# Split the upper half of the output projection by column half, prefetch one expert weight piece earlier, and reorder the last residual tiles and router steps on the tensor and vector engines

A Trainium2 kernel in raw Bass, reviewed for correctness before it was run.

## The reference

~~~python
import math
import jax, jax.numpy as jnp
from jax import lax
import numpy as np
D_MODEL = 1024
BATCH = 1
SEQ = 512
DEPTH = 1
D_MIX = D_MODEL
D_POOL = D_MIX // 2
POOL_WINDOWS = (2, 4, 8, 16)
N_POOL_GROUPS = len(POOL_WINDOWS)
POOL_GROUP = D_POOL // N_POOL_GROUPS
D_SSM = D_MIX - D_POOL
SSM_GROUP = 16
N_SSM_GROUPS = D_SSM // SSM_GROUP
SSM_STATE = 64
N_DIR = 2
DT_MIN = 0.001
DT_MAX = 0.1
N_EXPERT_GROUPS = 4
EXPERTS_PER_GROUP = 8
TOP_K_IN_GROUP = 2
D_EXPERT = D_MODEL // 4
D_PLE = 256
RMS_EPS = 1e-6
kernel_name = 'hymba_pool_s5_hmoe_block'
F32 = jnp.float32
def rmsnorm(x, g):
    xf = x.astype(F32)
    y = xf * lax.rsqrt(jnp.mean(xf * xf, axis=-1, keepdims=True) + RMS_EPS)
    return (y * g.astype(F32)).astype(x.dtype)
def centred_window_mean(x, w):
    s = x.shape[1]
    xf = x.astype(F32)
    cs = jnp.concatenate([jnp.zeros_like(xf[:, :1]), jnp.cumsum(xf, axis=1)], axis=1)
    t = jnp.arange(s)
    lo = jnp.clip(t - w // 2, 0, s)
    hi = jnp.clip(t - w // 2 + w, 0, s)
    total = jnp.take(cs, hi, axis=1) - jnp.take(cs, lo, axis=1)
    return total / (hi - lo).astype(F32)[None, :, None]
def pool_mixer(u, pool_w, pool_scale):
    outs = []
    for gi, w in enumerate(POOL_WINDOWS):
        ug = u[..., gi * POOL_GROUP:(gi + 1) * POOL_GROUP]
        diff = (centred_window_mean(ug, w) - ug.astype(F32)).astype(u.dtype)
        outs.append(diff @ pool_w[gi])
    return jnp.concatenate(outs, axis=-1) * pool_scale
def ssm_scan_direction(u_c, lam_bar, b_bar, c):
    bu = jnp.einsum('bsgc,gnc->bsgn', u_c, b_bar)
    a = jnp.broadcast_to(lam_bar, bu.shape)
    def combine(left, right):
        a_l, b_l = left
        a_r, b_r = right
        return a_l * a_r, a_r * b_l + b_r
    _, states = lax.associative_scan(combine, (a, bu), axis=1)
    return jnp.einsum('bsgn,gcn->bsgc', states, c).real
def ssm_mixer(u, a_re, a_im, log_dt, b_re, b_im, c_re, c_im, d, glu_w, glu_b):
    bsz, s, _ = u.shape
    uf = u.astype(F32)
    u_c = uf.reshape(bsz, s, N_SSM_GROUPS, SSM_GROUP).astype(jnp.complex64)
    y = uf * d.astype(F32)
    for di in range(N_DIR):
        lam = lax.complex(a_re[di].astype(F32), a_im[di].astype(F32))
        dt = jnp.exp(log_dt[di].astype(F32))[:, None]
        lam_bar = jnp.exp(lam * dt)
        b_bar = ((lam_bar - 1.0) / lam)[..., None] * lax.complex(b_re[di].astype(F32), b_im[di].astype(F32))
        c = lax.complex(c_re[di].astype(F32), c_im[di].astype(F32))
        if di == 0:
            yd = ssm_scan_direction(u_c, lam_bar, b_bar, c)
        else:
            yd = jnp.flip(ssm_scan_direction(jnp.flip(u_c, axis=1), lam_bar, b_bar, c), axis=1)
        y = y + yd.reshape(bsz, s, D_SSM)
    z = jax.nn.gelu(y)
    gate = jax.nn.sigmoid(z @ glu_w.astype(F32) + glu_b.astype(F32))
    return (z * gate).astype(u.dtype)
def hierarchical_moe(v, grp_w, grp_b, exp_w, exp_b, w_gate, w_up, w_down):
    bsz, s, dm = v.shape
    t = v.reshape(-1, dm)
    tf = t.astype(F32)
    grp_prob = jax.nn.softmax(tf @ grp_w.astype(F32) + grp_b.astype(F32), axis=-1)
    grp_p, grp_idx = lax.top_k(grp_prob, 1)
    exp_logits = jnp.einsum('td,gde->tge', tf, exp_w.astype(F32)) + exp_b.astype(F32)
    sel_logits = jnp.take_along_axis(exp_logits, grp_idx[:, :, None], axis=1)[:, 0]
    exp_prob = jax.nn.softmax(sel_logits, axis=-1)
    top_w, top_idx = lax.top_k(exp_prob, TOP_K_IN_GROUP)
    top_w = top_w / jnp.sum(top_w, axis=-1, keepdims=True)
    exp_comb = jnp.sum(jax.nn.one_hot(top_idx, EXPERTS_PER_GROUP, dtype=F32) * top_w[..., None], axis=1)
    combine = jax.nn.one_hot(grp_idx[:, 0], N_EXPERT_GROUPS, dtype=F32)[:, :, None] * (grp_p * exp_comb)[:, None, :]
    out = jnp.zeros((t.shape[0], dm), F32)
    for g in range(N_EXPERT_GROUPS):
        hg = jax.nn.silu(jnp.einsum('td,edf->tef', t, w_gate[g])) * jnp.einsum('td,edf->tef', t, w_up[g])
        hg = hg * combine[:, g, :, None].astype(hg.dtype)
        out = out + jnp.einsum('tef,efd->td', hg, w_down[g]).astype(F32)
    return out.astype(v.dtype).reshape(bsz, s, dm)
def setup_inputs(seed: int = 0) -> dict:
    key = jax.random.key(seed)
    ks = jax.random.split(key, 32)
    L = DEPTH
    G, N, C = N_SSM_GROUPS, SSM_STATE, SSM_GROUP
    GE, E, F = N_EXPERT_GROUPS, EXPERTS_PER_GROUP, D_EXPERT
    nrm = lambda k, shape, scale: jax.random.normal(k, shape, F32) * scale
    a_im_base = jnp.pi * jnp.arange(N, dtype=F32)
    return {
        'x': jax.random.normal(ks[0], (BATCH, SEQ, D_MODEL), F32),
        'p': jax.random.normal(ks[1], (DEPTH, BATCH, SEQ, D_PLE), F32),
        'g_mix': 1.0 + nrm(ks[2], (L, D_MODEL), 0.05),
        'w_in': nrm(ks[3], (L, D_MODEL, D_MIX), D_MODEL ** -0.5),
        'pool_w': nrm(ks[4], (L, N_POOL_GROUPS, POOL_GROUP, POOL_GROUP), POOL_GROUP ** -0.5),
        'pool_scale': 1.0 + nrm(ks[5], (L, D_POOL), 0.05),
        'ssm_a_re': -0.5 + nrm(ks[6], (L, N_DIR, G, N), 0.01),
        'ssm_a_im': a_im_base + nrm(ks[7], (L, N_DIR, G, N), 0.01),
        'ssm_log_dt': jax.random.uniform(ks[8], (L, N_DIR, G), F32, math.log(DT_MIN), math.log(DT_MAX)),
        'ssm_b_re': nrm(ks[9], (L, N_DIR, G, N, C), (2 * C) ** -0.5),
        'ssm_b_im': nrm(ks[10], (L, N_DIR, G, N, C), (2 * C) ** -0.5),
        'ssm_c_re': nrm(ks[11], (L, N_DIR, G, C, N), 0.5),
        'ssm_c_im': nrm(ks[12], (L, N_DIR, G, C, N), 0.5),
        'ssm_d': nrm(ks[13], (L, D_SSM), 1.0),
        'glu_w': nrm(ks[14], (L, D_SSM, D_SSM), D_SSM ** -0.5),
        'glu_b': nrm(ks[15], (L, D_SSM), 0.02),
        'w_out': nrm(ks[16], (L, D_MIX, D_MODEL), D_MIX ** -0.5),
        'g_ffn': 1.0 + nrm(ks[17], (L, D_MODEL), 0.05),
        'router_grp_w': nrm(ks[18], (L, D_MODEL, GE), D_MODEL ** -0.5),
        'router_grp_b': nrm(ks[19], (L, GE), 0.01),
        'router_exp_w': nrm(ks[20], (L, GE, D_MODEL, E), D_MODEL ** -0.5),
        'router_exp_b': nrm(ks[21], (L, GE, E), 0.01),
        'exp_w_gate': nrm(ks[22], (L, GE, E, D_MODEL, F), D_MODEL ** -0.5),
        'exp_w_up': nrm(ks[23], (L, GE, E, D_MODEL, F), D_MODEL ** -0.5),
        'exp_w_down': nrm(ks[24], (L, GE, E, F, D_MODEL), F ** -0.5),
        'g_ple': 1.0 + nrm(ks[25], (L, D_MODEL), 0.05),
        'ple_gate_w': nrm(ks[26], (L, D_MODEL, D_MODEL), D_MODEL ** -0.5),
        'ple_gate_b': nrm(ks[27], (L, D_MODEL), 0.02),
        'ple_proj_w': nrm(ks[28], (L, D_PLE, D_MODEL), D_PLE ** -0.5),
        'g_final': 1.0 + nrm(ks[29], (D_MODEL,), 0.05),
    }
def reference(x, p, g_mix, w_in, pool_w, pool_scale, ssm_a_re, ssm_a_im, ssm_log_dt,
              ssm_b_re, ssm_b_im, ssm_c_re, ssm_c_im, ssm_d, glu_w, glu_b, w_out,
              g_ffn, router_grp_w, router_grp_b, router_exp_w, router_exp_b,
              exp_w_gate, exp_w_up, exp_w_down, g_ple, ple_gate_w, ple_gate_b,
              ple_proj_w, g_final):
    h = x
    for i in range(DEPTH):
        u = rmsnorm(h, g_mix[i])
        z = u @ w_in[i]
        a = pool_mixer(z[..., :D_POOL], pool_w[i], pool_scale[i])
        s = ssm_mixer(z[..., D_POOL:], ssm_a_re[i], ssm_a_im[i], ssm_log_dt[i],
                      ssm_b_re[i], ssm_b_im[i], ssm_c_re[i], ssm_c_im[i], ssm_d[i],
                      glu_w[i], glu_b[i])
        h = h + jnp.concatenate([a, s], axis=-1) @ w_out[i]
        h = h + hierarchical_moe(rmsnorm(h, g_ffn[i]), router_grp_w[i], router_grp_b[i],
                                 router_exp_w[i], router_exp_b[i], exp_w_gate[i],
                                 exp_w_up[i], exp_w_down[i])
        gate = jax.nn.sigmoid(rmsnorm(h, g_ple[i]) @ ple_gate_w[i] + ple_gate_b[i])
        h = h + gate * (p[i] @ ple_proj_w[i])
    return rmsnorm(h, g_final)
_drawn_inputs = setup_inputs
def setup_inputs(seed=0):
    import zlib
    import numpy as np
    out = dict(_drawn_inputs(seed))
    spreads = {}
    factors = {'ssm_a_re': 200.0,
     'glu_b': 17.111,
     'router_grp_b': 6.151,
     'router_exp_b': 5.533,
     'g_ple': 7.125,
     'ple_gate_b': 44.974,
     'ssm_a_im': 2.733,
     'ssm_b_re': 2.979,
     'ssm_b_im': 2.879,
     'ssm_c_im': 2.823}
    for name, (base, spread) in spreads.items():
        noise = np.random.default_rng([zlib.crc32(name.encode()), seed]).standard_normal(out[name].shape)
        drawn = base * np.exp(spread * noise) if base else spread * noise
        out[name] = __import__('jax').numpy.asarray(drawn.astype(out[name].dtype))
    for name, factor in factors.items():
        out[name] = (out[name] * factor).astype(out[name].dtype)
    return out
~~~

## The kernel before

This version passed the check below.

Parts that the change does not touch are left out, as marked.

~~~python
from contextlib import ExitStack
import concourse.bass as bass
import numpy as np
from concourse import mybir
ALU = mybir.AluOpType
ACT = mybir.ActivationFunctionType
AX = mybir.AxisListType
F32 = mybir.dt.float32
I32 = mybir.dt.int32
P = 128
T = 512
DM = 1024
NT = T // P
KC = DM // P
DP = 512
WINDOWS = (2, 4, 8, 16)
PAD = 8
PW_ = T + 2 * PAD
G = 32
CH = 16
NS = 64
L = 8
NCH = T // L
GB = 8
NB = G // GB
NG = 4
NEG = 8
NE = NG * NEG
DE = 256
DPLE = 256
EPS = 1e-6
CAP = 64
ROUNDS = T // CAP
PIECE = 2048
NPIECE = 22
LOADS = 8
YBUF = 3
XBUF = 2
TWO_PI = 6.283185307179586
PI_LO = 3.1415925
# ... lines 41 to 43 left out
ROUND = 12582912.0
EMPTY = 2 * T
def constants():
# ... lines 47 to 58 left out
    pair = (2 * (np.arange(NT)[None, :, None] * P + np.arange(P)[:, None, None])
            + np.arange(2)[None, None, :]).reshape(P, 2 * NT).astype(np.float32)
    half = (np.arange(P) // CAP).astype(np.float32)[:, None]
    place = np.broadcast_to((np.arange(P) % CAP).astype(np.float32), (P, P))
    return np.ascontiguousarray(np.concatenate([ident, tri, ones, edge, number, lower, pair, half, place], 1),
                                np.float32)
C_ID, C_TRI, C_ONE, C_EDGE, C_NUM, C_LOW, C_PAIR, C_HALF, C_PLACE, C_END = (
# ... lines 66 to 85 left out
def build(nc, A, out):
    ctx = ExitStack()
    with ctx:
        def sb(name, width, dt=F32):
            return ctx.enter_context(nc.sbuf_tensor(name, [P, width], dt))
        def sem(name):
            return ctx.enter_context(nc.semaphore(name))
        def scratch(name, shape, dt=F32):
            return nc.dram_tensor(name, shape, dt, kind="Internal").ap()
        ALL = (0, P)
        FWD, BWD = (0, NS), (NS, P)
        ring = sb("ring", 12 * PIECE)
        h = sb("h", NT * DM)
        big = sb("big", KC * DM)
        ut = sb("ut", KC * T)
        moe = sb("moe", 6144)
# ... lines 102 to 118 left out
        bank = [ctx.enter_context(nc.psum_tensor(f"bank{k}", [P, 512], F32)) for k in range(8)]
        V_MIX, V_FFN, V_PLE, V_POOL, V_D, V_GLU, V_FB = 0, 8, 36, 24, 28, 32, 44
# ... lines 121 to 124 left out
        R_CW, R_CWN = 0, 4608
        R_U = 9216
        R_BB, R_BBI = R_U + 2048, R_U + 2048 + 528
        R_CL = R_BB + 1056
        R_W = R_CL + 1024
        R_T = R_W + 2048
        R_X = R_T + 4096
        R_CRAW = R_CW
        R_K = R_W
        R_PW = R_T
        R_PC = R_PW + 18 * G
        R_CS, R_CD = R_PC + 27 * G, R_PC + 27 * G + 512
        R_TMP = R_CD + 512
        R_GLU = R_T
        R_Y = R_U
        R_YC = R_X
        R_ZG = R_X + 2048
        R_LAM = R_X
        R_BRAW = R_X + 2560
        assert R_TMP + 1152 <= R_X and R_X + 65 * 64 <= 12 * PIECE
        B_KB, KB = 0, 48
        M_WT, M_XO, M_XN = 0, 0, 0
        M_PT, M_PW = 4096, 4096 + 2 * PW_
        M_XT, M_SG, M_HT, M_Y, M_XG = 0, 2048, 2304, 2560, 4096
        Z_SSM, Z_POOL = 0, NB * T
        Q = {"oh": M_XG, "X1": M_XT + DM, "X30": M_XT + DM, "X31": M_XT + DM + NT * P}
# ... lines 151 to 169 left out
        ld_x = [sem(f"ld_x{t}") for t in range(NT)]
        ld_wout0, ld_wlow, ld_wout1, ld_glu, ld_ppw, ld_wple, ld_fin = (
            sem(n) for n in ("ld_wout0", "ld_wlow", "ld_wout1", "ld_glu", "ld_ppw", "ld_wple", "ld_fin"))
        gu_ready = [sem(f"gu_ready{k}") for k in range(LOADS)]
        down_ready = [sem(f"down_ready{k}") for k in range(LOADS)]
# ... lines 175 to 194 left out
        scan_a, scan_b, xo_fwd, xo_bwd, y_ps, y_even, y_odd, yt_ps = (
            sem(n) for n in ("scan_a", "scan_b", "xo_fwd", "xo_bwd", "y_ps", "y_even", "y_odd", "yt_ps"))
        yd_done, zg_done, glu_ps, gate_done, cat_done, wo1_ps, h_done = (
            sem(n) for n in ("yd_done", "zg_done", "glu_ps", "gate_done", "cat_done", "wo1_ps", "h_done"))
        v_done, log_ps, logit_sb = sem("v_done"), sem("log_ps"), sem("logit_sb")
        v_stored = sem("v_stored")
# ... lines 201 to 217 left out
        B_PIN, B_TMP, B_WT = 2, 3, 4
        E_BANK = (6, 6, 6, 4)
        PS_A2, PS_T1, PS_T2 = 0, 4 * G, 6 * G
        K_BANK = (2, 1, 6, 7, 4, 5)
        Y_BANK, A_BANK, P_BANK = (0, 1, 2, 4), (5, 6, 7), (2, 4, 2, 4)
        YT_BANK, G_BANK = (3, 0, 5, 1), (2, 4, 7, 6)
        XO_CUT = (0, 12, 24, 36, 48, 58, NCH)
        ZP_ORDER, M_ORDER = (3, 2, 1, 0), (0, 2, 1, 3)
# ... lines 226 to 228 left out
        PP_BANK = (0, 6)
        P_ROWS, P_PROJ = 19, (21, 23, 25, 27)
        H_BANK = (0, 2, 4, 2)
        ROOT3 = tuple(NT + t + 1 for t in range(NT))
        ROOT4 = tuple(2 * NT + t + 1 for t in range(NT))
        SPOT, AFTER = list(range(NPIECE)), [None] * NPIECE
# ... lines 235 to 239 left out
        def place(p):
            i = SPOT[p]
            return ((ring, i * PIECE) if i < 12 else (big, (i - 12) * PIECE) if i < 16 else
                    (zbuf, (i - 16) * PIECE) if i < 18 else (h, (i - 18) * PIECE) if i < 20 else (ut, (i - 20) * PIECE))
        E_RN, E_SG, E_O = 2 * PIECE, 4 * PIECE, 2 * PIECE
        E_PPW, E_PIN, E_PPT = 10 * PIECE, 11 * PIECE, 11 * PIECE + NT * DPLE
        NA = NT - 1
        E_WPLE = (8 * PIECE, 0)
        O_SLOT, O_Y = 3 * PIECE, (NE - 3) % YBUF
        E_S = E_PIN
        M_GF, M_BP = 4096, 5120
# ... lines 251 to 264 left out
        def load_piece(eng, e, k, to, done):
            w = (wg_d, wu_d, wd_d)[k]
            eng.dma_start(at(to[0], ALL, to[1], [[1, PIECE]]),
                          w[e].rearrange("(p j) f -> p (j f)", p=P)).then_inc(done, 16)
        def weights(eng, p):
            e, k = p // 3, p % 3
            load_piece(eng, e, k, place(p), gu_ready[e % LOADS] if k < 2 else down_ready[e % LOADS])
        @block.sync
        def _(sp):
# ... lines 274 to 277 left out
            for j, done in ((0, ld_win0), (KC // 2, ld_winb)):
                sp.dma_start(at(big, ALL, j * DP, [[DP, KC // 2], [1, DP]]),
                             dr(A["w_in"], DP + j * P * DM, [[DM, P], [P * DM, KC // 2], [1, DP]])).then_inc(done, 16)
            for n, name in enumerate(("ssm_b_re", "ssm_b_im")):
# ... lines 282 to 295 left out
            sp.dma_start(at(vrow, (20, 28), 0, [[1, P]]), dr(A["g_ffn"], 0, [[P, KC], [1, P]])).then_inc(ld_vec, 16)
            sp.dma_start(at(big, ALL, KC * DP, [[DP, KC], [1, DP]]),
                         dr(A["w_in"], 0, [[DM, P], [P * DM, KC], [1, DP]])).then_inc(ld_win1, 16)
            sp.wait_ge(turned_ps, KC)
# ... lines 300 to 308 left out
                         ).then_inc(ld_poolw, 16)
            sp.dma_start(at(rbias, ALL, NG, [[1, NE]]), dr(A["router_exp_b"], 0, [[0, P], [1, NE]])
                         ).then_inc(ld_poolw, 16)
            for m in range(NB):
                sp.wait_ge(zs_done, m + 1)
                for g in range(GB):
                    sp.dma_start(dr(z_d, (m * GB + g) * NCH, [[G * NCH, CH], [CH * G * NCH, L], [1, NCH]]),
                                 at(zbuf, (CH * g, CH * g + CH), Z_SSM + m * T, [[NCH, L], [1, NCH]])
                                 ).then_inc(zs_stored, 16)
                sp.wait_ge(zs_stored, 16 * GB * (m + 1))
                sp.dma_start(at(ring, ALL, R_U + m * T, [[1, T]]),
                             dr(z_d, m * T, [[G * NCH, P], [1, T]])).then_inc(u_ready[m], 16)
            sp.wait_ge(k_ps, 6)
            for c, done in ((2, ld_wout0), (0, ld_wlow)):
                sp.dma_start(at(big, ALL, c * DM, [[DM, 2], [1, DM]]),
                             dr(A["w_out"], c * P * DM, [[DM, P], [P * DM, 2], [1, DM]])).then_inc(done, 16)
            sp.wait_ge(k_done, 6)
            for hh in range(2):
                for row, slot, lag, n in ((0, 1, 8, 7), (CH, 2, 0, 7), (2 * CH, 0, 7, 1)):
                    p0 = hh * NS + row
                    sp.dma_start(dr(k_d, hh * 16 * CH * 15 * CH + lag * CH,
                                    [[15 * CH, CH], [CH * 15 * CH, 16], [1, n * CH]]),
                                 at(ring, (p0, p0 + CH), R_K + slot * CH, [[9 * CH, 16], [1, n * CH]])
                                 ).then_inc(k_stored, 16)
            sp.wait_ge(k_stored, 16 * 6)
            sp.wait_ge(cw_built, NB)
            for s in range(L):
                sp.dma_start(at(ring, (CH * s, CH * s + CH), R_T, [[P, G], [1, P]]),
                             dr(k_d, (L - 1 - s) * CH, [[15 * CH, CH], [CH * 15 * CH, G], [1, P]])
                             ).then_inc(toep_ready, 16)
            sp.wait_ge(zp_ps, NB)
            sp.dma_start(at(big, ALL, 4 * DM, [[DM, 4], [1, DM]]),
                         dr(A["w_out"], 4 * P * DM, [[DM, P], [P * DM, 4], [1, DM]])).then_inc(ld_wout1, 16)
            sp.wait_ge(tu_done, 1)
            sp.dma_start(at(ring, ALL, R_GLU, [[DP, 4], [1, DP]]),
                         dr(A["glu_w"], 0, [[DP, P], [P * DP, 4], [1, DP]])).then_inc(ld_glu, 16)
            sp.wait_ge(y_ps, NB)
            for p in range(4):
                weights(sp, p)
            sp.wait_ge(yt_ps, NB)
            for p in range(4, 6):
                weights(sp, p)
            sp.wait_ge(wo0_ps, 2 * NT)
            for p in (12, 13, 20):
                weights(sp, p)
            sp.wait_ge(cat_done, NB)
            for p in range(6, 12):
                weights(sp, p)
            sp.wait_ge(wo1_ps, 2 * NT)
            for p in (14, 15, 21):
                weights(sp, p)
            sp.wait_ge(turned_ps, KC + 1 + NT)
            sp.wait_ge(h_stored, 16 * NT)
            sp.wait_ge(v_done, NT)
            for p in (18, 19):
                weights(sp, p)
            sp.wait_ge(v_stored, 16 * NT)
            sp.wait_ge(xT_ps, 2)
            for p in (16, 17):
                weights(sp, p)
            for p in range(NPIECE, 3 * NE):
                e, k = AFTER[p] // 3, AFTER[p] % 3
                if AFTER[p] == 34:
                    sp.wait_ge(dn_ps, 11)
                    sp.wait_ge(gu_ps, 12)
                    sp.dma_start(at(ring, ALL, E_PIN, [[DPLE, NT], [1, DPLE]]),
                                 dr(A["p"], 0, [[DPLE, P], [P * DPLE, NT], [1, DPLE]])).then_inc(ld_ppw, 16)
                    sp.dma_start(at(ring, ALL, E_PPW, [[DM, 2], [1, DM]]),
                                 dr(A["ple_proj_w"], 0, [[DM, P], [P * DM, 2], [1, DM]])).then_inc(ld_ppw, 16)
                sp.wait_ge(gu_ps if k < 2 else dn_ps, e + 1)
                weights(sp, p)
            with sp.If(most(sp) > CAP):
                with sp.Fori(1, ROUNDS) as r:
                    with sp.Fori(0, NE) as e0:
                        e = sp.snap(e0 + 0)
                        turn = sp.snap((r - 1) * NE + e0 + 1)
                        sp.wait_ge(o_turn, turn)
                        for k in range(3):
                            load_piece(sp, e, k, (ring, O_SLOT + k * PIECE), o_w)
                sp.wait_ge(o_w, 48 * NE * (ROUNDS - 1))
                sp.wait_ge(dn_ps, NE * ROUNDS)
            with sp.Else():
                pass
            def load_gate(half, first, n, done):
                sp.dma_start(at(ring, ALL, E_WPLE[half] + first * 512, [[512, n], [1, 512]]),
                             dr(A["ple_gate_w"], first * P * DM + half * 512, [[DM, P], [P * DM, n], [1, 512]])
                             ).then_inc(done, 16)
            def load_pairs(t):
                sp.dma_start(at(big, ALL, t * 2 * DM, [[1, 2 * DM]]),
                             dr(pairs_d, t * P * 2 * DM, [[2 * DM, P], [1, 2 * DM]])).then_inc(ld_pairs[t], 16)
            sp.wait_ge(gu_ps, NE - 5)
# ... lines 400 to 428 left out
        def _(act):
# ... lines 430 to 539 left out
            for k in range(6):
                n = 3 * 9 * CH if k < 5 else 9 * CH
                act.wait_ge(k_ps, k + 1)
                copy(at(ring, ALL, R_K + k * 27 * CH, [[1, n]]), bank[K_BANK[k]][:, 0:n], k_done)
# ... lines 544 to 698 left out
        def _(dve):
# ... lines 700 to 760 left out
            for lo, n in ((1, 1), (1, 2), (1, 4)):
# ... lines 762 to 775 left out
                if n < 4:
                    own.do(ins)
                else:
                    ins.then_inc(pow_done, 1)
            dve.wait_ge(pow_done, 1)
# ... lines 781 to 834 left out
            bb = [[R_BBI - R_BB, 2], [CH, G], [1, CH]]
            own.do(dve.memset(at(big, FWD, B_KB + CH, kb), 0.0))
            own.do(dve.memset(at(big, BWD, B_KB, kb), 0.0))
            own.settle()
            own.do(dve.tensor_copy(at(big, FWD, B_KB, kb), at(ring, FWD, R_BB, bb)))
            own.do(dve.tensor_copy(at(big, BWD, B_KB + CH, kb), at(ring, BWD, R_BB, bb)))
            own.settle()
            dve.tensor_copy(at(big, ALL, B_KB + 2 * CH, kb), grid(R_BB, bb)).then_inc(kb_done, 1)
            e_out(2)
            e_out(3)
# ... lines 845 to 872 left out
            for m in range(NB):
                dve.wait_ge(gate_done, m + 1)
                tt(at(ut, ALL, (4 + m) * T, [[1, L], [L, NCH]]), at(ring, ALL, R_ZG + m * T, [[NCH, L], [1, NCH]]),
                   at(ring, ALL, R_YC + m * T, [[NCH, L], [1, NCH]]), ALU.mult).then_inc(cat_done, 1)
            def residual(n):
                dve.wait_ge(wo1_ps, n + 1)
                hv = at(h, ALL, n * 512, [[1, 512]])
                tt(hv, bank[n][:, :], hv, ALU.add).then_inc(h_done, 1)
            def norm(t):
                inverse(S_RS2 + t, 1, NT + 1 + t)
            def turned(t):
                least(dve, log_ps, t - 1)
                for n in range(2):
                    dve.wait_ge(turned_ps, KC + 1 + (t if t < NA else NA + n))
                    tt(at(moe, ALL, M_XG + t % 2 * DM + n * 512, [[P, 4], [1, P]]),
                       at(bank[H_BANK[t] + n], ALL, 0, [[P, 4], [1, P]]),
                       at(vec, ALL, V_FB + 4 * n, [[1, 4], [0, P]]), ALU.mult).then_inc(ut_done, 1)
            def logits(t):
                dve.wait_ge(log_ps, t + 1)
                dve.scalar_tensor_tensor(at(logit, ALL, t * 36, [[1, 36]]), bank[H_BANK[t]][:, 0:36],
                                         at(small, ALL, S_RS2 + t, [[1, 1]]), rbias[:, :], ALU.mult, ALU.add
                                         ).then_inc(logit_sb, 1)
            def qv(name, dims, off=0):
                return at(moe, ALL, Q[name] + off, dims)
            def cv(off, dims):
                return at(cst, ALL, off, dims)
            def peak(o, i, op=ALU.max):
                seq(dve.tensor_reduce(o, i, AX.X, op))
            def pick(o, a, b, c, op0, op1):
                return dve.scalar_tensor_tensor(o, a, b, c, op0, op1)
            dve.wait_ge(wo0_done, 2 * NT)
            dve.wait_ge(ld_poolw, 16 * 8)
            for n in range(4):
                residual(n)
            norm(0)
            turned(0)
            residual(4)
            residual(5)
            norm(1)
            turned(1)
            logits(0)
            turned(2)
            norm(2)
            logits(1)
            logits(2)
            one, four, eight = [[1, NA]], [[4, NA], [1, 4]], [[NEG, NA], [1, NEG]]
            tge = [[NE, NA], [NEG, NG], [1, NEG]]
            dve.wait_ge(logit_sb, NA)
            peak(qv("gm", one), at(logit, ALL, 0, [[36, NA], [1, 4]]))
            seq(tt(qv("d4", four), at(logit, ALL, 0, [[36, NA], [1, 4]]), qv("gm", [[1, NA], [0, 4]]), ALU.subtract))
            seq(pick(qv("g1", four), qv("d4", four), 0.0, cv(C_LOW, [[0, NA], [1, 4]]), ALU.is_equal, ALU.mult))
            peak(qv("g2", one), qv("g1", four))
            seq(tt(qv("goh", four), qv("g1", four), qv("g2", [[1, NA], [0, 4]]), ALU.is_equal))
            seq(tt(qv("pr", tge), qv("goh", [[4, NA], [1, 4], [0, NEG]]), at(logit, ALL, 4, [[36, NA], [NEG, NG], [1, NEG]]),
                   ALU.mult))
            peak(qv("sel", eight), qv("pr", [[NE, NA], [1, NEG], [NEG, NG]]), ALU.add)
            def first_best(src, best, a, b, hot):
                peak(qv(best, one), qv(src, eight))
                seq(tt(qv(a, eight), qv(src, eight), qv(best, [[1, NA], [0, NEG]]), ALU.is_equal))
                seq(tt(qv(a, eight), qv(a, eight), cv(C_LOW, [[0, NA], [1, NEG]]), ALU.mult))
                peak(qv(b, one), qv(a, eight))
                seq(tt(qv(hot, eight), qv(a, eight), qv(b, [[1, NA], [0, NEG]]), ALU.is_equal))
            first_best("sel", "m1", "q1", "q2", "oh1")
            residual(6)
            seq(pick(qv("s2", eight), qv("oh1", eight), -3.0e38, qv("sel", eight), ALU.mult, ALU.add))
            first_best("s2", "m2", "q3", "q4", "oh2")
            own.do(dve.memset(qv("px", [[1, NE]]), 0.0))
            for k in (1, 2):
                own.do(tt(qv(f"M{k}", tge), qv("goh", [[4, NA], [1, 4], [0, NEG]]),
                          qv(f"oh{k}", [[NEG, NA], [0, NG], [1, NEG]]), ALU.mult))
            own.settle()
            seq(tt(qv("MS", [[1, NA * NE]]), qv("M1", [[1, NA * NE]]), qv("M2", [[1, NA * NE]]), ALU.add))
            for t in range(NA):
                ins = tt(qv("px", [[1, NE]], (t + 1) * NE), qv("px", [[1, NE]], t * NE), qv("MS", [[1, NE]], t * NE),
                         ALU.add)
                if t < NA - 1:
                    seq(ins)
                else:
                    ins.then_inc(mask_done, 1)
            def first_pair(t0, n):
                dve.wait_ge(rank_ps, 1 if t0 == 0 else 2)
                seq(pick(qv("rk", [[2, n], [1, 2]], 2 * t0), at(bank[5], ALL, t0 * NE, [[NE, n], [1, 2]]), 1.0,
                         qv("MS", [[NE, n], [1, 2]], t0 * NE), ALU.add, ALU.mult))
                pick(qv("X1", [[P, n], [CAP, 2], [1, CAP]], t0 * P), cv(C_PLACE, [[0, n], [CAP, 2], [1, CAP]]), 1.0,
                     qv("rk", [[2, n], [1, 2], [0, CAP]], 2 * t0), ALU.add, ALU.is_equal).then_inc(x1_done, 1)
            dve.wait_ge(half_in, 1)
            dve.tensor_scalar(at(small, ALL, S_HALF, [[1, 1]]), at(small, ALL, S_HALF, [[1, 1]]), 1.0 / DM, EPS, ALU.mult,
                              ALU.add).then_inc(half_root, 1)
            residual(7)
            turned(NA)
            first_pair(0, NA)
            norm(NA)
            logits(NA)
            def last(name, dims, width):
                return qv(name, dims, NA * width)
# ... lines 968 to 1109 left out
            def combine(t):
# ... lines 1111 to 1113 left out
                for n in range(2):
                    hv = at(h, ALL, t * DM + n * 512, [[1, 512]])
                    for k, col in enumerate((S_W1, S_W2)):
                        dve.scalar_tensor_tensor(hv, at(big, ALL, t * 2 * DM + k * DM + n * 512, [[1, 512]]),
                                                 at(small, ALL, col + t, [[1, 1]]), hv, ALU.mult, ALU.add
                                                 ).then_inc(comb, 1)
# ... lines 1120 to 1155 left out
            for t in range(NT - 1):
# ... lines 1157 to 1160 left out
                if t == 0:
                    combine(NT - 1)
                    inverse(S_RS3 + NT - 1, 1, NT + ROOT3[NT - 1])
                else:
                    final(t - 1)
            gate(2 * NT - 2)
# ... lines 1167 to 1332 left out
        def _(pe):
# ... lines 1334 to 1337 left out
            def win(m, dst, col, between=None):
                order = (1, 3, 5, 7, 0, 2, 4, 6)
                for j in order:
                    if between and j == order[4]:
                        between()
                    last = mm(bank[dst][:, :], at(big, ALL, col + j * DP + m * P, [[1, P]]),
                              at(ut, ALL, j * T, [[1, T]]), j == order[0], j == order[-1])
                return last
# ... lines 1346 to 1367 left out
            for j in range(KC):
# ... lines 1369 to 1371 left out
                if j == KC // 2 + 1:
                    lam_turned()
                last = mm(bank[0][:, :], at(big, ALL, j * DP, [[1, P]]), at(ut, ALL, j * T, [[1, T]]),
                          j == 0, j == KC - 1)
            last.then_inc(win_ps, 1)
# ... lines 1377 to 1386 left out
            def z_pool(i, between=None):
                pe.wait_ge(ld_win1, 16)
                if i < 2:
                    pe.wait_ge(zs_done, i + 3)
                else:
                    pe.wait_ge(zp_done, i - 1)
                if i == 3:
# ... lines 1394 to 1425 left out
            w_rows(3, 0)
            z_pool(1, lambda: w_rows(3, 1))
            end_states(2)
            end_states(3)
            z_pool(2)
            pe.wait_ge(e_done, 4 * NB)
            pe.wait_ge(cw_built, NB)
            pe.wait_ge(kb_done, 1)
            pe.wait_ge(zp_done, 2)
            for pos in range(16):
                dst, col = bank[K_BANK[pos // 3]], pos % 3 * 9 * CH
                for hh in range(2):
                    g = hh * 16 + pos
                    for k, c_off in enumerate((R_CW, R_CWN)):
                        last = mm(dst[hh * NS:(hh + 1) * NS, col:col + 9 * CH],
                                  at(big, ALL, B_KB + (k * G + g) * KB, [[1, NS]]),
                                  rv(c_off + g * 9 * CH, 9 * CH), k == 0, k == 1)
                if pos % 3 == 2 or pos == 15:
                    last.then_inc(k_ps, 1)
            z_pool(3)
            def pool_out(i):
                m = ZP_ORDER[i]
                pe.wait_ge(diff_done, i + 1)
                least(pe, a_done, i - 1)
                mm(bank[P_BANK[i]][:, :], at(moe, ALL, M_PW + m * P, [[1, P]]),
                   at(zbuf, ALL, Z_POOL + m * PW_ + PAD, [[1, T]]), True, True).then_inc(a_ps, 1)
            def wout(n, dst, chunks):
                t, half = n // 2, n % 2
                for c in chunks:
                    if n == 0 and c >= 4:
                        pe.wait_ge(cat_done, c - 3)
                    last = mm(bank[dst][:, :], at(ut, ALL, c * T + t * P, [[1, P]]),
                              at(big, ALL, c * DM + half * 512, [[1, 512]]), c == chunks[0], c == chunks[-1])
                return last
            def wout0(n):
                least(pe, wo0_sb, n - 2)
                wout(n, A_BANK[n % 3], (3, 2, 1, 0)).then_inc(wo0_ps, 1)
            def wout0_part(n, chunks):
                t, half = n // 2, n % 2
                for c in chunks:
                    got = mm(bank[A_BANK[n]][:, :], at(ut, ALL, c * T + t * P, [[1, P]]),
                             at(big, ALL, c * DM + half * 512, [[1, 512]]), c == 3, c == 0, True)
                return got
            pe.wait_ge(ld_poolw, 16 * 8)
            pe.wait_ge(k_done, 6)
            pool_out(0)
            pool_out(1)
            pe.wait_ge(ld_wout0, 16)
            pe.wait_ge(a_done, 2)
            wout0_part(0, (3, 2))
            pool_out(2)
            wout0_part(1, (3, 2))
            pool_out(3)
            wout0_part(2, (3, 2))
            pe.wait_ge(ld_wlow, 16)
            pe.wait_ge(a_done, 4)
            for n in range(3):
                wout0_part(n, (1, 0)).then_inc(wo0_ps, 1)
            for n in range(3, 7):
                wout0(n)
            pe.wait_ge(toep_ready, 16 * L)
            pe.wait_ge(zp_done, 4)
            def chunk_rows(b, hh):
                return bank[Y_BANK[b]][hh * NS:(hh + 1) * NS, :]
# ... lines 1490 to 1503 left out
                                      rv(c_off + g * 9 * CH + CH, P), False, k == 3 and ri == 1, True)
                last.then_inc(y_ps, 1)
            def y_turned(m):
                hh, half = m // 2, m % 2
                pe.wait_ge(y_even, half + 1)
                pe.wait_ge(y_odd, half + 1)
                parts = (hh * NS, (hh + 1) * NS)
                for s in range(L):
                    last = pe.transpose(bank[YT_BANK[m]][:, s * NCH:(s + 1) * NCH],
                                        at(ring, parts, R_Y + half * 2 * T + s * P, [[1, P]]),
                                        at(cst, parts, C_ID + hh * NS, [[1, NS]]))
                last.then_inc(yt_ps, 1)
            pe.wait_ge(xo_fwd, len(XO_CUT) - 1)
            pe.wait_ge(xo_bwd, len(XO_CUT) - 1)
            for b in range(NB):
                y_rows(b)
            pe.wait_ge(wo0_sb, 7)
            y_turned(0)
            y_turned(2)
            wout0(7)
            y_turned(1)
            y_turned(3)
            pe.wait_ge(ld_glu, 16)
            pe.wait_ge(wo0_sb, 8)
            for m in range(NB):
                for i, c in enumerate(M_ORDER):
                    if m == 0:
                        pe.wait_ge(zg_done, i + 1)
                    last = mm(bank[G_BANK[m]][:, :], rv(R_GLU + c * DP + m * P, P), rv(R_ZG + c * T, T),
                              i == 0, i == NB - 1)
                last.then_inc(glu_ps, 1)
            pe.wait_ge(ld_wout1, 16)
            def turned(t):
                for n in range(2):
                    pe.wait_ge(h_done, 2 * (t + 1) if t < NA else 2 * t + n + 1)
                    for j in range(4 * n, 4 * n + 4):
                        rows = pe.transpose(bank[H_BANK[t] + n][:, (j % 4) * P:(j % 4 + 1) * P],
                                            at(h, ALL, t * DM + j * P, [[1, P]]), ident)
                    if t == NA:
                        rows.then_inc(turned_ps, 1)
                        if n == 0:
                            rank(0)
                if t < NA:
                    rows.then_inc(turned_ps, 1)
            def logits(t):
                for j in range(KC):
                    if j % 4 == 0:
                        pe.wait_ge(ut_done, KC + 2 * (t + 1) if t < NA or j else KC + 2 * t + 1)
                    got = mm(bank[H_BANK[t]][:, 0:36], at(moe, ALL, M_XG + t % 2 * DM + j * P, [[1, P]]),
                             at(rw, ALL, j * 36, [[1, 36]]), j == 0, j == KC - 1)
                got.then_inc(log_ps, 1)
            def rank(part):
                pe.wait_ge(mask_done, part + 1)
                if part == 0:
                    mm(bank[5][:, 0:NA * NE], at(cst, ALL, C_TRI, [[1, P]]), at(moe, ALL, Q["MS"], [[1, NA * NE]]),
                       True, False, True)
                    mm(bank[5][:, 0:NT * NE], at(cst, ALL, C_ONE, [[1, P]]), at(moe, ALL, Q["px"], [[1, NT * NE]]),
                       False, False, True)
                    got = mm(bank[5][:, NT * NE:(NT + 1) * NE], at(cst, ALL, C_ONE, [[1, P]]),
                             at(moe, ALL, Q["px"] + NA * NE, [[1, NE]]), False, False, True)
                else:
                    mm(bank[5][:, NA * NE:NT * NE], at(cst, ALL, C_TRI, [[1, P]]), at(moe, ALL, Q["MS"] + NA * NE, [[1, NE]]),
                       False, False, True)
                    got = mm(bank[5][:, NT * NE:(NT + 1) * NE], at(cst, ALL, C_ONE, [[1, P]]),
                             at(moe, ALL, Q["MS"] + NA * NE, [[1, NE]]), False, True, True)
                got.then_inc(rank_ps, 1)
            def picked(t):
                pe.wait_ge(x1_done, 1 if t < NA else 2)
                pe.wait_ge(v_done, t + 1)
                for j in range(KC):
                    got = mm(bank[j // 4 * 6][:, (j % 4) * P:(j % 4 + 1) * P], at(zbuf, ALL, t * DM + j * P, [[1, P]]),
                             at(moe, ALL, Q["X1"] + t * P, [[1, P]]), t == 0 and j % 4 == 0, t == NA, True)
                    if t == NA and j % 4 == 3:
                        got.then_inc(xT_ps, 1)
            def wout1(n):
                wout(n, n, range(4, 8)).then_inc(wo1_ps, 1)
            for n in range(4):
                wout1(n)
            turned(0)
            wout1(4)
            wout1(5)
            turned(1)
            logits(0)
            turned(2)
            logits(1)
            logits(2)
            wout1(6)
            wout1(7)
            turned(NA)
            logits(NA)
            picked(0)
            picked(1)
            rank(1)
            picked(2)
            picked(NA)
            def table():
                pe.wait_ge(place_done, 1)
                for n in range(2 * NT):
                    got = mm(bank[6][:, 0:NE], at(moe, ALL, Q["oh"] + n * P, [[1, P]]),
                             at(moe, ALL, Q["rh"] + n * NE, [[1, NE]]), n == 0, n == 2 * NT - 1)
                got.then_inc(tbl_ps, 1)
            def p_rows():
                pe.wait_ge(ld_ppw, 32)
                pe.wait_ge(xT_sb, P_ROWS + 3)
                for k in range(NT):
                    for j in range(2):
                        rows = pe.transpose(bank[PP_BANK[j]][:, k * P:(k + 1) * P], rv(E_PIN + k * DPLE + j * P, P), ident)
                rows.then_inc(ppt_ps, 1)
            def proj(e, n):
                t, half = n // 2, n % 2
                pe.wait_ge(ppt_sb, 4)
                pe.wait_ge(xT_sb, e + 3)
                for j in range(2):
                    got = mm(bank[PP_BANK[n % 2]][:, :], rv(E_PPT + j * T + t * P, P),
                             rv(E_PPW + j * DM + half * 512, 512), j == 0, j == 1)
                got.then_inc(pp_ps, 1)
            def slots(x):
                pe.wait_ge(x1_done, 4 if x == NE - 1 else 3)
                for t in range(NT):
                    got = pe.transpose(bank[7 if x == NE - 1 else 1][:, t * P:(t + 1) * P], at(moe, ALL, Q[f"X{x}"] + t * P, [[1, P]]), ident)
                got.then_inc(ppt_ps, 1)
            def combined(t):
                for n in range(2):
                    parts = (n * CAP, (n + 1) * CAP)
                    for x in (NE - 2, NE - 1):
                        turned = (at(ring, parts, E_S + t * P, [[1, P]]) if x == NE - 1 else
                                  at(small, parts, S_S30 + t * P, [[1, P]]) if t < 2 else at(rw, parts, (t - 2) * P, [[1, P]]))
                        got = mm(bank[2 * t + n][:, :], turned, at(moe, parts, M_Y + x % YBUF * 512, [[1, 512]]),
                                 x == NE - 2, x == NE - 1, True)
# ... lines 1633 to 1703 left out
            with pe.If(most(pe) > CAP):
                with pe.Fori(1, ROUNDS) as r:
                    with pe.Fori(0, NE) as e:
# ... lines 1707 to 1715 left out
                        pe.wait_ge(o_w, dma48)
                        gate_up(0, 0, (ring, O_SLOT), (ring, O_SLOT + PIECE), 1).then_inc(gu_ps, 1)
                        pe.wait_ge(hg_sb, h_count)
                        h_rows().then_inc(hT_ps, 1)
                        pe.wait_ge(hT_sb, count)
                        down(0, (ring, O_SLOT + 2 * PIECE), 4).then_inc(dn_ps, 1)
                pe.wait_ge(dn_sb, NE * ROUNDS)
            with pe.Else():
# ... lines 1724 to 1728 left out
            def gate(n):
                t, half = n // 2, n % 2
                for j in range(KC):
                    if j % 4 == 0:
                        pe.wait_ge(ut_done, KC + 2 * NT + 2 * t + 1 + j // 4)
                    last = mm(bank[n][:, :], at(ut, ALL, j * T + t * P, [[1, P]]), rv(E_WPLE[half] + j * 512, 512),
                              j == 0, j == KC - 1)
                last.then_inc(gate_ps, 1)
# ... lines 1737 to 1751 left out
_INS = ["x", "p", "g_mix", "w_in", "pool_w", "pool_scale", "ssm_a_re", "ssm_a_im", "ssm_log_dt", "ssm_b_re",
        "ssm_b_im", "ssm_c_re", "ssm_c_im", "ssm_d", "glu_w", "glu_b", "w_out", "g_ffn", "router_grp_w",
        "router_grp_b", "router_exp_w", "router_exp_b", "exp_w_gate", "exp_w_up", "exp_w_down", "g_ple",
        "ple_gate_w", "ple_gate_b", "ple_proj_w", "g_final"]
def kernel(**inputs):
# ... lines 1757 to 1762 left out
    for name, value in given.items():
        a = np.ascontiguousarray(value)
        arrays[f"in_{name}_dram"] = a
        aps[name] = nc.dram_tensor(f"in_{name}_dram", a.shape, mybir.dt.from_np(a.dtype), kind="ExternalInput").ap()
    out = nc.dram_tensor("out_0_dram", (1, T, DM), F32, kind="ExternalOutput").ap()
# ... lines 1768 to 1771 left out
~~~

## The change

The upper four row chunks of `w_out` are stored in `big` one column half after the other, so each half fills exactly one 2048-column expert piece. The seventh output tile, the last user of the first half, moves ahead of the router work of tiles 1 and 2. Expert piece 14 can then be loaded after seven output tiles instead of eight. The matching residual add moves up on the vector engine, which shortens the path to the last tile's norm, transposes and routing.

~~~diff
--- before.py
+++ after.py
@@ -336,10 +336,12 @@
                 sp.dma_start(at(ring, (CH * s, CH * s + CH), R_T, [[P, G], [1, P]]),
                              dr(k_d, (L - 1 - s) * CH, [[15 * CH, CH], [CH * 15 * CH, G], [1, P]])
                              ).then_inc(toep_ready, 16)
             sp.wait_ge(zp_ps, NB)
-            sp.dma_start(at(big, ALL, 4 * DM, [[DM, 4], [1, DM]]),
-                         dr(A["w_out"], 4 * P * DM, [[DM, P], [P * DM, 4], [1, DM]])).then_inc(ld_wout1, 16)
+            for half in range(2):
+                sp.dma_start(at(big, ALL, 4 * DM + half * PIECE, [[512, 4], [1, 512]]),
+                             dr(A["w_out"], 4 * P * DM + half * 512, [[DM, P], [P * DM, 4], [1, 512]])
+                             ).then_inc(ld_wout1, 16)
             sp.wait_ge(tu_done, 1)
             sp.dma_start(at(ring, ALL, R_GLU, [[DP, 4], [1, DP]]),
                          dr(A["glu_w"], 0, [[DP, P], [P * DP, 4], [1, DP]])).then_inc(ld_glu, 16)
             sp.wait_ge(y_ps, NB)
@@ -353,10 +355,12 @@
                 weights(sp, p)
             sp.wait_ge(cat_done, NB)
             for p in range(6, 12):
                 weights(sp, p)
+            sp.wait_ge(wo1_ps, 2 * NT - 1)
+            weights(sp, 14)
             sp.wait_ge(wo1_ps, 2 * NT)
-            for p in (14, 15, 21):
+            for p in (15, 21):
                 weights(sp, p)
             sp.wait_ge(turned_ps, KC + 1 + NT)
             sp.wait_ge(h_stored, 16 * NT)
             sp.wait_ge(v_done, NT)
@@ -910,8 +914,9 @@
             residual(5)
             norm(1)
             turned(1)
             logits(0)
+            residual(6)
             turned(2)
             norm(2)
             logits(1)
             logits(2)
@@ -932,9 +937,8 @@
                 seq(tt(qv(a, eight), qv(a, eight), cv(C_LOW, [[0, NA], [1, NEG]]), ALU.mult))
                 peak(qv(b, one), qv(a, eight))
                 seq(tt(qv(hot, eight), qv(a, eight), qv(b, [[1, NA], [0, NEG]]), ALU.is_equal))
             first_best("sel", "m1", "q1", "q2", "oh1")
-            residual(6)
             seq(pick(qv("s2", eight), qv("oh1", eight), -3.0e38, qv("sel", eight), ALU.mult, ALU.add))
             first_best("s2", "m2", "q3", "q4", "oh2")
             own.do(dve.memset(qv("px", [[1, NE]]), 0.0))
             for k in (1, 2):
@@ -1453,10 +1457,11 @@
                 t, half = n // 2, n % 2
                 for c in chunks:
                     if n == 0 and c >= 4:
                         pe.wait_ge(cat_done, c - 3)
+                    w = c * DM + half * 512 if c < 4 else 4 * DM + half * PIECE + (c - 4) * 512
                     last = mm(bank[dst][:, :], at(ut, ALL, c * T + t * P, [[1, P]]),
-                              at(big, ALL, c * DM + half * 512, [[1, 512]]), c == chunks[0], c == chunks[-1])
+                              at(big, ALL, w, [[1, 512]]), c == chunks[0], c == chunks[-1])
                 return last
             def wout0(n):
                 least(pe, wo0_sb, n - 2)
                 wout(n, A_BANK[n % 3], (3, 2, 1, 0)).then_inc(wo0_ps, 1)
@@ -1531,9 +1536,9 @@
                         pe.wait_ge(zg_done, i + 1)
                     last = mm(bank[G_BANK[m]][:, :], rv(R_GLU + c * DP + m * P, P), rv(R_ZG + c * T, T),
                               i == 0, i == NB - 1)
                 last.then_inc(glu_ps, 1)
-            pe.wait_ge(ld_wout1, 16)
+            pe.wait_ge(ld_wout1, 32)
             def turned(t):
                 for n in range(2):
                     pe.wait_ge(h_done, 2 * (t + 1) if t < NA else 2 * t + n + 1)
                     for j in range(4 * n, 4 * n + 4):
@@ -1583,12 +1588,12 @@
             wout1(4)
             wout1(5)
             turned(1)
             logits(0)
+            wout1(6)
             turned(2)
             logits(1)
             logits(2)
-            wout1(6)
             wout1(7)
             turned(NA)
             logits(NA)
             picked(0)
~~~

## The check

The check is the build for the chip, then a run in the instruction-level simulator with its race detector on. The run must end, and the outputs must be finite and agree with the reference within bounds. The ways it can end:

A. it passes
B. a data race: two accesses to the same memory (SBUF, PSUM or DRAM) that nothing orders, a PSUM bank conflict among them
C. a semaphore race: a wait that different increments can meet, or an increment or clear that is not ordered with a wait and can change what the wait sees
D. deadlock or hang: instructions wait on each other for ever, whether the build finds the cycle, the simulator stops, or the run times out
E. NaN or inf turns up in an output or on the way
F. wrong values: finite, but they differ from the reference by more than the check allows
G. a read of memory that was never written or still holds another tile's data, or an access out of bounds
H. the build refuses the kernel: no space, an operand or instruction that the hardware rules do not allow, or a check of the builder such as low-precision accumulation
I. the chip stops the program with an error

## The review, before the run

**Layout of `w_out` in `big`.** The DMA writes `4 * DM + half * PIECE` with `[[512, 4], [1, 512]]`, from row `4*P + c*P + p` and column `half*512 + f`. `wout` reads `4 * DM + half * PIECE + (c - 4) * 512` for `c >= 4`, which matches. Chunks below 4 keep `c * DM + half * 512`. The range stays 4096..8191, written after `sp.wait_ge(zp_ps, NB)` as before. Safe.

**`ld_wout1`.** Two DMAs of 16 each now share it, and the PE waits for 32, the full total. A partial mix of the two cannot satisfy that wait. Safe.

**Piece 14.** If the left-out code keeps `SPOT[14] = 14`, it lands in `big` 4096..6143, which is half 0. Half 0 is read by `wout1(0)`, `(2)`, `(4)` and `(6)`. The PE issues tiles in order 0..7, so `wo1_ps >= 7` means `wout1(6)` has finished. `wout1(7)` reads 6144..8191. Pieces 15 and 21 (the latter over `ut` chunks 4..7) still wait for 8. Safe.

**Bank 6 for the earlier `wout1(6)`.** Its former user is the GLU product (`G_BANK[3]`). `wout1(0)` waits for all four `cat_done`, each of which follows `gate_done`. The next writer, `picked`, follows `turned(NA)`, which waits for `h_done >= 7`. Safe.

**Deadlock.** DVE `residual(6)` needs `wo1_ps >= 7`, and the PE issues `wout1(6)` right after `logits(0)` with no new wait. PE `turned(2)` needs `h_done >= 6`, given by `residual(5)`. No cycle appears.

**Bank 2 between router tiles 1 and 3.** `H_BANK = (0, 2, 4, 2)`, so tiles 1 and 3 share banks 2 and 3.
- PE `logits(1)` writes `bank[2][:, 0:36]`. DVE `logits(1)` reads it after `log_ps >= 2` and signals only `logit_sb`.
- PE `turned(NA)` with `n = 0` then transposes four blocks into all 512 columns of bank 2. Its only wait is `h_done >= 2 * t + n + 1`, which is 7.

In the old order `residual(6)` stood after `first_best("sel", ...)`, behind DVE `logits(1)`, `logits(2)` and the `logit_sb` wait. The seventh `h_done` therefore also proved that bank 2 had been read.

The new DVE order is `logits(0)`, `residual(6)`, `turned(2)`, `norm(2)`, `logits(1)`. The seventh `h_done` now arrives before `logits(1)` has started on the DVE.

The other PE waits between its `logits(1)` and `turned(NA)` do not help:
- `logits(2)` waits for `ut_done >= KC + 6`, which DVE `turned(2)` supplies, still before DVE `logits(1)`.
- `wout1(7)` has no wait, since only `n == 0` waits on `cat_done`.
- `rank(0)` waits on `mask_done`, but it is called after the `n = 0` transposes.

So nothing orders the DVE read of `bank[2][:, 0:36]` before the PE write. If `norm(2)` is held up waiting for its root, the PE can finish `logits(2)` and `wout1(7)` and overwrite tile 1's logits. The Trainium skill's PSUM page also says that a TensorE write and a VectorE access on one bank and quadrant at the same time raise a collision.

In usual timing `wout1(7)` may give the DVE enough slack to read first. That is not an ordering, so a detector that follows semaphores should report it even when the values come out right.

**Bank 3 and the rest.** Bank 3 is last read by DVE `turned(1)`, which `ut_done` covers. Bank 0's logits are read before `residual(6)`, so the later `picked` is still ordered. The `M_XG` double buffer keeps its `log_ps` wait. Numerics are unchanged: same products, same accumulation order.

**Least trusted place:** the `h_done` wait of PE `turned(NA)` on bank 2, which lost the ordering it had inherited from the position of `residual(6)`.

Chances: A 11%, B 82%, C 2%, D 1%, E 0.5%, F 2%, G 0.5%, H 0.5%, I 0.5%.

Forecast: B

## The result

The version failed with a data race.

~~~text
PsumBankConflict: PSUM bank conflict (core 0): PE WRITE(bank2) and the earlier DVE READ(bank2) both use PSUM bank 2, partitions 0-31, and nothing orders them: the earlier instruction is DVE instruction #404 and engine PE is only synchronized with DVE instructions through #402. Two engines may not access one 2048-byte PSUM bank within the same 32-partition quadrant at the same time, reads included and whether or not their bytes overlap (here partitions 0-127 on DVE and 0-127 on PE): the bank is one single-ported RAM per partition and the hardware does not arbitrate. On trn2 the NEFF runs to completion and NRT reports TRAINIUM_NC_ERROR_TYPE_PSUM_COLLISION (NRT_EXEC_COMPLETED_WITH_ERR, code 1004), a colliding read can return corrupted data and a colliding Activation or DVE write is mostly dropped; measured for every pairing of a PE write, an Activation read or write and a DVE read or write in one block, clean across quadrants and across banks. Order the two with a semaphore wait, or put them on different banks. (neuron-cc's scheduler fences such pairs, in a pass concourse does not run; Tile serializes the accesses to each PSUM bank.)
Prior Instruction I-1681 : DVE TensorScalarPtr wait:S[log_ps]>=2 out=[dt.float32@logit_set+36:[[144, 128], [1, 36]]] in=[dt.float32@bank2_set:[[512, 128], [1, 36]], dt.float32@small_set+25:[[320, 128], [1, 1]], dt.float32@rbias_set:[[36, 128], [1, 36]]] op0=AluOpType.mult reverse0=False op1=AluOpType.add reverse1=False apply_transpose=False is_tensor_scalar_addr=False is_scalar_tensor_tensor=True is_tensor_tensor_scan=False negate_second_output=False  update:S[logit_sb]++1
Current Instruction I-3521 :  PE Matmult wait:S[h_done]>=7 out=[dt.float32@bank2_set:[[512, 128], [1, 128]]] in=[dt.float32@cst_set:[[625, 128], [1, 128]], dt.float32@h_set+3072:[[4096, 128], [1, 128]]] start_tensor_calc=True stop_tensor_calc=True is_transpose=True tile_size=(128, 128) tile_position=(0, 0) 
~~~

## The repair

A later version passed the same check. Against the failing version:

~~~diff
--- before.py
+++ after.py
@@ -1588,18 +1588,19 @@
             wout1(4)
             wout1(5)
             turned(1)
             logits(0)
             wout1(6)
             turned(2)
             logits(1)
             logits(2)
             wout1(7)
+            pe.wait_ge(logit_sb, 2)
             turned(NA)
             logits(NA)
             picked(0)
             picked(1)
             rank(1)
             picked(2)
             picked(NA)
             def table():
                 pe.wait_ge(place_done, 1)
~~~

## Why

**What the two instructions are.** The earlier one waits on `log_ps>=2`, writes `logit_set+36` and reads 36 columns of bank 2. In `logits(t)` on the vector engine the wait is `t + 1` and the output offset is `t * 36`, so this is `logits(1)`. The later one is a transpose that waits on `h_done>=7` and reads `h_set+3072`. In `turned(t)` on the tensor engine the input offset is `t * DM + j * P`, and 3072 is `3 * DM`, so this is the first transpose of `turned(NA)`. Both use bank 2 because `H_BANK = (0, 2, 4, 2)` gives tiles 1 and 3 the same bank.

**The ordering that was lost.** For `n = 0`, `turned(NA)` waits only for `2 * t + n + 1`, which is 7. The seventh `h_done` comes from `residual(6)`.

Before the change, `residual(6)` stood after `first_best("sel", "m1", "q1", "q2", "oh1")`. That is behind `logits(1)`, `logits(2)` and `dve.wait_ge(logit_sb, NA)`. The seventh `h_done` therefore proved, without saying so, that tile 1's logits had left bank 2.

The change moves `residual(6)` up to just after `logits(0)`. The vector engine now runs `residual(6)`, `turned(2)`, `norm(2)`, `logits(1)`, so the seventh `h_done` comes before the read it used to cover.

**No other wait covers it.** The last earlier wait of the tensor engine on the vector engine is in its `logits(2)`: `ut_done` at `KC + 6`, given by the second product of the vector engine's `turned(2)`. That product also stands before `logits(1)`. `wout1(7)` adds no wait, and `rank(0)` is called after the `n = 0` transposes. The tool says the same: the read is instruction #404 and the tensor engine is synchronized only through #402. That #402 is the last product of `turned(2)` fits the order, but the body of `inverse` is left out, so the count is not closed line by line.

**The repair.** The one added line is `pe.wait_ge(logit_sb, 2)` before `turned(NA)`. In the printed code, `logit_sb` rises once at the end of each vector `logits(t)`, in the order 0, 1, 2 and then 3. A value of 2 therefore means that the read for tile 1 has completed. The wait names the event that frees bank 2, so it cures the fault and does not merely hide it.

It adds no cycle. Vector `logits(1)` needs `log_ps >= 2`, which the tensor engine's `logits(1)` gives earlier in its own order. The repaired version passed.

**Lines with no part in it.** The split layout of `w_out`, the two loads with the wait for 32, and the early load of piece 14 are all unchanged in the repaired version, which passed. Moving `wout1(6)` lets `residual(6)` run early, but it stays where it is and needs no correction.

**Not settled.** The message shows a missing order, not that the accesses overlapped in time. Whether the failing version would have given wrong logits is not shown. Nothing shows what the added wait costs in time.

## On a chip

It can do harm on a chip. The Trainium skill's PSUM page says that a TensorE write and a VectorE read of one bank and quadrant at the same time raise a collision error and can return wrong data; by the code, a transpose that finishes first would also replace tile 1's logits. How often the timing allows either is not shown.

## The review in hindsight

The review was right, and for the reason the tool gave. The deciding step was to ask what the seventh `h_done` had proved in the old order, and not only whether `residual(6)` still had its inputs. It then went through the tensor engine's waits between its `logits(1)` and `turned(NA)` one by one and found that the best of them, `ut_done >= KC + 6`, still falls before the vector engine's `logits(1)`.

One step of the race argument rests on less than printed code. "If `norm(2)` is held up waiting for its root" depends on the body of `inverse`, which is left out. The verdict does not need it, since the order is missing whether or not `norm(2)` stalls.

## What to carry to other kernels

When an instruction that signals a semaphore is moved earlier in its engine's stream, list every wait on that semaphore and ask which older instructions of that engine the wait used to cover as well. For each PSUM bank that serves two tiles, find the last read of the first tile and the wait in front of the next write, and check that the signal comes from that read, from a later instruction of the reading engine that cannot signal before the read has completed (a sequencer-only instruction such as a nop can), or from an instruction that another engine issues after it has waited, directly or through further engines, for one of these (as `cat_done` follows `gate_done` here). If it does not, wait on the semaphore that the last read itself raises.
